# A change to a kernel

A Trainium2 kernel in raw Bass. Each change is traced through the code before it is run; then its result is given, and at the end why.

## The inputs

From the reference program:

~~~python
D_MODEL = 1024
BATCH = 1
SEQ = 256
DEPTH = 2
RNN_WIDTH = 1024
RNN_BLOCKS = 16
RNN_CONV = 4
LRU_C = 8.0
NSA_HEADS = 16
NSA_KV_HEADS = 4
HEAD_DIM = 64
GQA_REP = NSA_HEADS // NSA_KV_HEADS
CMP_BLOCK = 32
CMP_STRIDE = 16
CMP_HIDDEN = 128
SLC_BLOCK = 64
SLC_TOPK = 4
WINDOW = 256
Q_CHUNK = 64
FORCE_BONUS = 1.0e4
ROPE_THETA = 500000.0
ROPE_DIM = HEAD_DIM // 4
SC_WIDTH = D_MODEL
SC_CONV = 3
D_FF = 2816
FFN_CONV = 3
EPS = 1e-6
NEG = -1e30
AB_SPLITS = (RNN_WIDTH, RNN_WIDTH, NSA_HEADS * HEAD_DIM) + (NSA_KV_HEADS * HEAD_DIM,) * 6 + (3 * NSA_HEADS,)
AB_IN = sum(AB_SPLITS)
AB_MIX = RNN_WIDTH + NSA_HEADS * HEAD_DIM
GRID_W = 64
CTX_LEN = 256
MIX_W = D_MODEL
POOL_W = MIX_W // 2
POOL_GROUPS = 4
POOL_WINDOWS = (2, 4, 8, 16)
POOL_GC = POOL_W // POOL_GROUPS
MLA_HEADS = 8
QK_NOPE = 64
QK_ROPE = 32
V_HEAD = 64
Q_LORA = D_MODEL // 4
KV_LORA = D_MODEL // 4
IN_W = POOL_W + Q_LORA + KV_LORA + QK_ROPE
ROPE_AXIS = QK_ROPE // 2
ROPE_BASE = 10000.0
Q_BLOCK = 128
def setup_inputs(seed=0):
    out = dict(first_inputs(seed))
    for name, value in second_inputs(seed + 1).items():
        if name != "x":
            out[name + "_2"] = value
    return out
def setup_inputs(seed=0):
    import zlib
    import numpy as np
    out = dict(_drawn_inputs(seed))
    spreads = {}
    factors = {'norm_ffn_post': 3.023,
     'lru_b_r': 8.0,
     'lru_b_i': 6.581,
     'cmp_pe_k': 8.0,
     'cmp_pe_v': 7.321,
     'sc_conv_b': 5.784,
     'ffn_conv_b': 3.211,
     'ctx_2': 8.0,
     'c_ctx_2': 8.0,
     'ada_b_2': 3.625,
     'pool_scale_2': 50.67,
     'q_norm_2': 8.0,
     'q_up_2': 8.0,
     'kv_norm_2': 8.0,
     'kv_up_2': 5.479,
     'hy_conv_b_2': 8.0,
     'hy_fb1_2': 6.082,
     'hy_fb2_2': 5.454,
     'hy_fb3_2': 3.773,
     'hy_freq_2': 8.0}
    for name, (base, spread) in spreads.items():
        noise = np.random.default_rng([zlib.crc32(name.encode()), seed]).standard_normal(out[name].shape)
        drawn = base * np.exp(spread * noise) if base else spread * noise
        out[name] = __import__('jax').numpy.asarray(drawn.astype(out[name].dtype))
    for name, factor in factors.items():
        out[name] = (out[name] * factor).astype(out[name].dtype)
    return out
~~~

## The kernel

This version passes the check below. Parts that the changes do not touch are left out, as marked.

~~~python
import math
from contextlib import ExitStack
import numpy as np
import concourse.bass as bass
from concourse import mybir
F32 = mybir.dt.float32
U32 = mybir.dt.uint32
ALU = mybir.AluOpType
ACT = mybir.ActivationFunctionType
AX = mybir.AxisListType
P = 128
T = 256
D = 1024
KT = D // P
TILES = 32
CH = TILES * P
RING = 7
BANKS = 8
NEG = -1e30
HEADS, KVH, HD, REP = 16, 4, 64, 4
NCMP, CMPB, CMPS = 15, 32, 16
FF, FT = 2816, 22
# ... lines 23 to 29 stand in the diff
def column_plan():
    names = [("c", 8), ("c_ctx", 8), ("c2", 8), ("mod_b", 4 * 48),
             ("g_mix_pre", 16), ("g_mix_post", 16), ("g_ffn_pre", 16), ("g_ffn_post", 16),
             ("ab_conv_w", 32), ("ab_conv_b", 8), ("lru_b_r", 8), ("lru_b_i", 8), ("lru_lam", 8),
             ("pe_t", 32), ("sc_conv_w", 24), ("sc_conv_b", 8),
# ... lines 35 to 41 stand in the diff
        at += w
    return out, at
COL, NCOL = column_plan()
def const_plan():
# ... lines 46 to 52 stand in the diff
        at += w
    return out, at
CCOL, NCONST = const_plan()
def stage_list():
    s = ["D"] * 4
    s += [64, "D", "D", 64, "D", "D", 32, "D", 64, "D", 32, "D", 32, "D", 32, 32, 128]
# ... lines 59 to 65 left out
def chunk_plan():
    kinds, open_tiles, waiting = [], 0, 0
    for s in stage_list():
# ... lines 69 to 74 left out
        for _ in range(s):
# ... lines 76 to 78 left out
            if open_tiles == 0:
                kinds += ["D"] * waiting
                waiting = 0
    kinds += ["D"] * waiting
    return kinds
KINDS = chunk_plan()
# ... lines 85 to 87 left out
MOE_BASE = len(KINDS)
# ... lines 89 to 131 left out
def host_consts():
    c = np.zeros((P, NCONST), np.float32)
    def put(name, a):
        at, w = CCOL[name]
        assert a.shape[1] == w, name
        c[:a.shape[0], at:at + w] = a
# ... lines 138 to 154 left out
    tt = np.arange(T)[:, None]
# ... lines 156 to 161 left out
    rows = np.repeat(np.arange(T // 64, dtype=np.float32), 64)
# ... lines 163 to 170 left out
    put("kr_cos", kc)
    put("kr_sin", ks)
    put("kr_r", rotation(ROPE, kp))
    mc, ms = np.ones((96, T), np.float32), np.zeros((96, T), np.float32)
    mc[NOPE:], ms[NOPE:] = kc, ks
    put("mla_cos", mc)
# ... lines 177 to 182 stand in the diff
    t = np.arange(T)
    out = np.zeros((T, 4, T), np.float32)
    for g, w in enumerate((2, 4, 8, 16)):
        lo, hi = np.clip(t - w // 2, 0, T), np.clip(t + w // 2, 0, T)
        for a in range(T):
            out[lo[a]:hi[a], g, a] = np.float32(1.0) / np.float32(hi[a] - lo[a])
        out[t, g, t] -= 1.0
    return out
def hyena_tables():
# ... lines 192 to 196 left out
    lo, hi = math.log(1e-2) / 1.5, math.log(1e-2) / 0.3
    deltas = np.abs(np.linspace(lo, hi, D, dtype=np.float32))
    return z, np.exp(-t * deltas).astype(np.float32)
def host_layout(a):
    vec = np.zeros((P, NCOL), np.float32)
    def put(name, x):
        at, w = COL[name]
        assert x.shape[1] == w, (name, x.shape)
        vec[:x.shape[0], at:at + w] = x
# ... lines 206 to 219 left out
    put("hy_freq", a["hy_freq_2"][0][:, None])
    put("router", a["router_w_2"][0].reshape(KT, P, EXPERTS).transpose(1, 0, 2).reshape(P, -1))
    fw = np.zeros((64, 3 * 64), np.float32)
    fw[:33, :64] = a["hy_fw1_2"][0]
    fw[:, 64:128] = a["hy_fw2_2"][0]
    fw[:, 128:] = a["hy_fw3_2"][0]
# ... lines 226 to 232 stand in the diff
    w = a["ab_w_in"][0]
    off = np.cumsum([0, 1024, 1024, 1024] + [256] * 6 + [48])
    xr, gr, q, kc, vc, ks, vs, kw, vw, gl = (w[:, off[i]:off[i + 1]] for i in range(10))
    kcvc = np.concatenate([x[:, g * HD:(g + 1) * HD] for g in range(KVH) for x in (kc, vc)], 1)
    misc = [flat_tiles(gl.reshape(KT, P, 48).transpose(1, 0, 2).reshape(P, -1))]
# ... lines 238 to 283 left out
    n_chunks = MOE_BASE + EXPERTS * FEJ * 3
    stream = np.zeros((n_chunks, P, CH), np.float32)
# ... lines 286 to 291 left out
        stream[c] = blk.reshape(KT, P, 512).transpose(1, 0, 2).reshape(P, CH)
# ... lines 293 to 377 left out
class Count:
    def __init__(self, sems, bank_free):
        self.sems, self.bank_free, self.counts = sems, bank_free, {}
        self.sem = self.value = None
    def up(self, name):
        self.counts[name] = self.counts.get(name, 0) + 1
        self.sem, self.value = self.sems.sem(name), self.counts[name]
        return self.sem
    def frees(self, name, j=0):
        n = PRODUCT[name, j]
        self.sem, self.value = self.bank_free[n % BANKS], n // BANKS + 1
        return self.sem
def made(name, j=0):
    return PRODUCT[name, j] + 1
class Shared:
    def __init__(self, nc, ctx):
        self.nc, self.ctx, self.sems = nc, ctx, {}
    def sem(self, name):
        if name not in self.sems:
            self.sems[name] = self.ctx.enter_context(self.nc.semaphore(name))
        return self.sems[name]
    def sb(self, name, shape, dt=F32):
        return self.ctx.enter_context(self.nc.sbuf_tensor(name, shape, dt))
def build(nc, stream, vecs_d, consts_d, tables_d, x_d, ctx_d, out_d):
    with ExitStack() as ctx:
        s = Shared(nc, ctx)
        ring = s.sb("ring", [P, RING, CH])
        vecs = s.sb("vecs_sb", [P, NCOL])
        consts = s.sb("consts_sb", [P, NCONST])
        arena = s.sb("arena", [P, 7 * 2048])
        R = s.sb("R", [P, 3072])
        TMP = s.sb("TMP", [P, 2048])
        stage = s.sb("stage", [P, 2, 2, 260])
        mod_acc = s.sb("mod_acc", [P, 2, 512])
# ... lines 412 to 418 stand in the diff
        block = ctx.enter_context(nc.Block())
        def bank_of(name, j=0):
            return s.psum[:, PRODUCT[name, j] % BANKS, :]
# ... lines 422 to 428 left out
        def vec(name, i=0, n=1, rows=P):
            at = COL[name][0] + i
            return vecs[0:rows, at:at + n]
        def const(name, rows=P):
            at, w = CCOL[name]
            return consts[0:rows, at:at + w]
        X, H = feat(region(0)), feat(region(1))
# ... lines 436 to 438 left out
        XC, QRAW, QROT = feat(region(3)), feat(region(4)), feat(region(5))
        KCVC, KSKW = feat(region(3)), feat(R[:, 1024:2048])
# ... lines 441 to 481 left out
        moe_s = t4[:, 0:2, :]
        moe_h = t4[:, 2:4, :]
        moe_ht = region(3).rearrange("p (a n) -> p a n", a=4)[:, 0:2, :]
        TOK = region(4).rearrange("p (a n) -> p a n", a=2)
        XG = region(5)[:, 0:1024].rearrange("p (k t) -> p k t", t=P)
# ... lines 487 to 498 stand in the diff
        sines = TMP[0:64, 0:768].rearrange("p (j t) -> p j t", t=T)
        mstat = hyp[:, 16:64].rearrange("p (u c) -> p u c", c=3)
        modx = hyp[:, 64:80]
        comb_now = small[:, 304:306]
# ... lines 503 to 514 left out
        for j in range(4):
            for n in ("hx1", "hv", "hx0"):
# ... lines 517 to 523 stand in the diff
                for c in range(RING):
                    sp.wait_ge(s.sem(f"used{c}"), i)
                    src = stream[bass.ds(i * RING + c, 1), :, :].rearrange("a p n -> (a p) n")
                    sp.dma_start(ring[:, c, :], src).then_inc(s.sem(f"landed{c}"), 16)
            i = n_chunks // RING
# ... lines 529 to 543 stand in the diff
        @block.tensor
        def _(eng):
            state = {"tile": 0, "product": 0}
            read = []
            ident, ones = const("ident"), const("ones")
            def mm(out, lhsT, rhs, start=True, stop=True, signal=None):
# ... lines 550 to 554 left out
            def sign(ins, signal):
                if signal is not None:
                    ins.then_inc(s.sem(signal), 1)
                elif read:
                    ins.then_inc(s.sem(f"used{read.pop(0) % RING}"), 1)
# ... lines 560 to 566 left out
            def tiles(n=1, hold=False):
                t = state["tile"]
                c = P_CHUNKS[t // TILES]
                if t % TILES == 0:
                    eng.wait_ge(s.sem(f"landed{c % RING}"), 16 * (c // RING + 1))
# ... lines 572 to 591 left out
            def mod_sum():
# ... lines 593 to 596 left out
                eng.wait_ge(s.sem(f"used{c % RING}"), c // RING + 1)
# ... lines 598 to 600 left out
                for q in range(n):
                    acc = mod_acc[:, d % 2, :] if q < 4 else R[:, 512 * (d % 2):512 * (d % 2) + 512]
                    mm(b[:, q:q + 1], acc[:, (q % 4) * P:(q % 4 + 1) * P], ones[:, 0:1],
                       signal="product_ready" if q == n - 1 else None)
            def col_sums(name, j, src, ready, base, kt=KT, width=T):
                b = bank(name, j)
                for k in range(kt):
                    eng.wait_ge(s.sem(ready), base + k // 2 + 1)
# ... lines 609 to 619 left out
            def feed_forward(tag, mods_here, h_base):
# ... lines 621 to 624 left out
                        mod_sum()
                for j in range(4):
# ... lines 627 to 692 stand in the diff
                    ins.then_inc(s.sem(signal), 1)
            eng.wait_ge(s.sem("consts_loaded"), 48)
# ... lines 695 to 710 left out
            for j in range(4):
                eng.wait_ge(s.sem("conv_done"), j + 1)
                for name, w in (("r", w_r), ("i", w_i)):
                    b = bank(name, j)
                    for m in range(2):
                        k = 2 * j + m
                        mm(b[:, m * T:(m + 1) * T], w[:, k * P:(k + 1) * P], XC[:, k, :],
                           signal="product_ready" if m else None)
# ... lines 719 to 738 left out
            for j in range(6):
# ... lines 740 to 743 left out
                src = QRAW[:, 2 * j:2 * j + 2, :] if j < 4 else KSKW[:, 2 * (j - 4):2 * (j - 4) + 2, :]
# ... lines 745 to 749 left out
            for l in range(CMPB):
                for i in range(2):
                    rows = slice(64 * i, 64 * i + 64)
# ... lines 753 to 760 left out
            for g in range(KVH):
                mm(b[0:NCMP, g * HD:(g + 1) * HD], cmp_hid[:, 1, g * NCMP:(g + 1) * NCMP], vec("wv2", 0, HD),
                   signal="product_ready" if g == KVH - 1 else None)
            eng.wait_ge(*drained("cmp_o", 0))
            for a in range(2):
                scores = [bank("sc", 2 * a + half) for half in range(2)]
                for m in range(8):
                    for half in range(2):
                        rows = slice(64 * half, 64 * half + 64)
# ... lines 770 to 940 left out
            for j in range(3):
                rows = 33 if j == 0 else 64
# ... lines 943 to 948 left out
            for j in range(8):
                a, n = j // 4, j % 4
                mm(bank("filt", j), sines[0:64, 2, a * P:(a + 1) * P], wf[0:64, n * 512:(n + 1) * 512],
                   signal="product_ready")
# ... lines 953 to 956 left out
            for j in range(4):
                b = bank("wturn", j)
                eng.wait_ge(s.sem("w_ready"), j + 1)
                for i in range(4):
                    turn(b[:, i * P:(i + 1) * P], WF[:, 2 * j + i // 2, (i % 2) * P:(i % 2 + 1) * P],
                         signal="product_ready" if i == 3 else None)
# ... lines 963 to 999 left out
            for j in range(4):
                b = bank("tokens", j)
                for i in range(4):
                    m, a = 2 * j + i // 2, i % 2
                    turn(b[:, i * P:(i + 1) * P], H[:, m, a * P:(a + 1) * P],
                         signal="product_ready" if i == 3 else None)
            b = bank("places")
            eng.wait_ge(s.sem("chosen_ready"), 1)
            mm(b[:, 0:8], const("earlier"), chosen[:, 0, :])
            mm(b[:, 8:16], ones, chosen[:, 0, :], True, False)
            mm(b[:, 8:16], const("earlier"), chosen[:, 1, :], False, True)
            mm(b[:, 16:24], ones, chosen[:, 0, :], True, False)
            mm(b[:, 16:24], ones, chosen[:, 1, :], False, True, "product_ready")
# ... lines 1013 to 1027 stand in the diff
                         signal="product_ready" if i == 3 else None)
            col_sums("mean", 3, X, "z_ready", 12)
            col_sums("ssq", 11, SQ, "sq_ready", 44)
            assert state["product"] == len(PRODUCT), state["product"]
        @block.scalar
        def _(eng):
# ... lines 1034 to 1036 left out
            eng.dma_start(X, x_d).then_inc(s.sem("consts_loaded"), 16)
            eng.wait_ge(s.sem("consts_loaded"), 48)
            eng.wait_ge(s.sem("cleared"), 1)
            def f(out, in_, func=ACT.Copy, **kw):
                return eng.activation(out, in_, func, **kw)
            def halves(b):
                return feat(b)
            def pre_norm(n, layer, half, x_stage):
                for j in range(4):
                    if x_stage:
                        eng.wait_ge(s.sem("x1_ready"), 4 * (x_stage - 1) + j + 1)
                    f(SQ[:, 2 * j:2 * j + 2, :], X[:, 2 * j:2 * j + 2, :], ACT.Square).then_inc(own.up("sq_ready"), 1)
                eng.wait_ge(product_ready, made("ssq", 2 * n))
                b = bank_of("ssq", 2 * n)
                f(rstd[:, 0:T], b[:, 0:T], ACT.Sqrt, scale=1.0 / D, bias=eps_rms).then_inc(own.frees("ssq", 2 * n), 1)
# ... lines 1052 to 1055 left out
            def post_norm(n, name):
# ... lines 1057 to 1068 left out
                f(rstd[:, 0:T], b[:, 0:T], ACT.Sqrt, scale=1.0 / D, bias=eps_rms).then_inc(own.frees("ssq", n), 1)
# ... lines 1070 to 1076 left out
            def feed_forward(tag):
                for j in range(FT // 2):
                    if tag < 2:
# ... lines 1080 to 1083 left out
                        f(t4[:, 2 + j % 2, :], t4[:, j % 2, :], ACT.Silu).then_inc(own.up("silu"), 1)
# ... lines 1085 to 1172 left out
                    eng.wait_ge(s.sem("shifted"), u + 1)
# ... lines 1174 to 1259 left out
            for name, u in attention_order("mla", 2 * MH):
# ... lines 1261 to 1268 left out
                else:
                    h, a = u // 2, u % 2
                    rows = slice(64 * (h % 2), 64 * (h % 2) + 64)
                    f(MIXM[rows, 4 + h // 2, a * P:(a + 1) * P], b[0:VH, 0:P]).then_inc(own.frees(name, u), 1)
# ... lines 1273 to 1302 left out
            f(small[:, 264:266], small[:, 264:266], ACT.Exp).then_inc(own.up("top2_exp"), 1)
            for j in range(4):
                eng.wait_ge(product_ready, made("tokens", j))
                b = bank_of("tokens", j)
# ... lines 1307 to 1334 stand in the diff
            own = Count(s, bank_free)
            def tt(out, a, b, op=ALU.mult):
                return eng.tensor_tensor(out, a, b, op)
            def ts(out, a, s1, s2=None, op0=ALU.mult, op1=ALU.bypass):
                return eng.tensor_scalar(out, a, s1, s2, op0, op1)
            def stt(out, a, scalar, b, op0=ALU.mult, op1=ALU.add):
                return eng.scalar_tensor_tensor(out=out, in0=a, scalar=scalar, in1=b, op0=op0, op1=op1)
            def over(ap, n):
                return ap.unsqueeze(1).broadcast_to((ap.shape[0], n, ap.shape[1]))
            def along(ap, n):
                return ap.unsqueeze(2).broadcast_to((ap.shape[0], ap.shape[1], n))
            mods = [0, 0]
            def mod_read():
# ... lines 1348 to 1358 left out
                ts(small[:, 63:64], small[:, 0:1], 1.0).then_inc(own.up("mod_done"), 1)
            def mod_chunk():
# ... lines 1361 to 1365 left out
                eng.wait_ge(s.sem(f"landed{c % RING}"), 16 * (c // RING + 1))
# ... lines 1367 to 1382 left out
                ins.then_inc(s.sem(f"used{c % RING}"), 1)
                own.sem, own.value = s.sem(f"used{c % RING}"), c // RING + 1
# ... lines 1385 to 1583 left out
                eng.tensor_reduce(cstat[:, a, 0], cx[:, a], AX.X, ALU.max).then_inc(own.up("dve_step"), 1)
# ... lines 1585 to 1587 left out
                eng.tensor_reduce(cstat[:, a, 1], cx[:, a], AX.X, ALU.add).then_inc(own.up("dve_step"), 1)
# ... lines 1589 to 1607 left out
                eng.tensor_reduce(sstat[:, u, :, 0], x, AX.X, ALU.max, negate=True).then_inc(own.up("dve_step"), 1)
# ... lines 1609 to 1692 left out
                    eng.tensor_reduce(mstat[:, u, 0:1], b, AX.X, ALU.max, negate=True).then_inc(own.up("dve_step"), 1)
# ... lines 1694 to 1742 left out
            for half in range(2):
                for i in range(2):
# ... lines 1745 to 1758 left out
                        eng.tensor_copy(VS[0:1, 0, :], t4[0:1, 0, :]).then_inc(own.up("dve_step"), 1)
                        eng.tensor_copy(VS[0:1, 2, :], t4[0:1, 1, :]).then_inc(own.up("dve_step"), 1)
                        eng.wait_ge(own.sem, own.value)
                    ts(small[:, 63:64], small[:, 0:1], 1.0).then_inc(own.up("spectrum"), 1)
# ... lines 1763 to 1781 left out
            for a in range(2):
# ... lines 1783 to 1787 left out
                eng.tensor_copy(ids[:, e8], idx[:, a, :]).then_inc(own.up("dve_step"), 1)
                eng.wait_ge(own.sem, own.value)
                tt(gap[:, a:a + 1], top[:, 8 * a + 1:8 * a + 2], top[:, 8 * a:8 * a + 1], ALU.subtract).then_inc(own.up("dve_step"), 1)
                eng.wait_ge(own.sem, own.value)
            ts(small[:, 63:64], small[:, 0:1], 1.0).then_inc(own.up("top2"), 1)
            iota = vec("iota", 0, 8)
            for a in range(2):
                ts(chosen[:, a, :], iota, ids[:, 8 * a:8 * a + 1], None, ALU.is_equal).then_inc(own.up("dve_step"), 1)
                eng.wait_ge(own.sem, own.value)
                stt(chosen[:, a, :], iota, ids[:, 8 * a + 1:8 * a + 2], chosen[:, a, :], ALU.is_equal, ALU.add).then_inc(own.up("chosen_made"), 1)
                eng.wait_ge(own.sem, own.value)
            ts(small[:, 63:64], small[:, 0:1], 1.0).then_inc(own.up("chosen_ready"), 1)
            eng.memset(ACC, 0.0).then_inc(own.up("dve_step"), 1)
            eng.memset(table, 0.0).then_inc(own.up("dve_step"), 1)
            eng.wait_ge(s.sem("top2_exp"), 1)
            ts(den, gap, 1.0, None, ALU.add).then_inc(own.up("dve_step"), 1)
# ... lines 1804 to 1808 left out
            for a in range(2):
                ts(COMB[:, a, :], iota, ids[:, 8 * a:8 * a + 1], den[:, a:a + 1], ALU.is_equal, ALU.mult).then_inc(own.up("dve_step"), 1)
                ts(top[:, 8 * a:8 * a + 8], iota, ids[:, 8 * a + 1:8 * a + 2], gap[:, a:a + 1], ALU.is_equal, ALU.mult).then_inc(own.up("dve_step"), 1)
                eng.wait_ge(own.sem, own.value)
                tt(by_expert[:, 2 + a, :], COMB[:, a, :], top[:, 8 * a:8 * a + 8], ALU.add).then_inc(own.up("dve_step"), 1)
# ... lines 1814 to 1871 stand in the diff
    from concourse.bass_utils import run_bass_kernel_spmd
    a = {k: np.asarray(v) for k, v in inputs.items()}
    arrays = host_layout(a)
    nc = bacc.Bacc("TRN2", target_bir_lowering=False, num_devices=1, dynamic_dma_scratch_size=1024)
    aps = [nc.dram_tensor(f"in_{n}", v.shape, mybir.dt.from_np(v.dtype), kind="ExternalInput").ap()
# ... lines 1877 to 1882 left out
~~~

## The check

Each version is built for the chip and then run in the instruction-level simulator with its race detector on. The run must end, and the outputs must be finite and agree with the reference within bounds. A version can fail by a data race, a semaphore race, a deadlock, NaN or inf, wrong values, a read of memory that it has not written, or a refusal by the build. The simulator fills memory that was never written with NaN and refuses most reads of bytes that still belong to an earlier tile.

## Change 1, to the kernel above

~~~diff
--- before.py
+++ after.py
@@ -23,7 +23,14 @@
 MH, NOPE, ROPE, VH = 8, 64, 32, 64
 EXPERTS, FE = 8, 3584
 FEJ = FE // 512
-EXTRA = (2 * T - 1) // (P + 1)
+HALF = P // 2
+FULL = "full"
+SPLIT = "split"
+KIND = [FULL, SPLIT, FULL, SPLIT, FULL, SPLIT, SPLIT]
+BY_SIZE = [0, 4, 1, 5, 2, 6, 7, 3]
+ROOM = [P if r < 4 else HALF for r in BY_SIZE]
+LOOP_AT = len(KIND)
+EXTRA = 3
 NF = 512
 EPS_RMS, EPS_LN = 1e-6, 1e-5
 ALPHA = (2.0 * 2) ** 0.25
@@ -35,7 +42,8 @@
              ("ffn_conv_w", 2 * 3 * FT), ("ffn_conv_b", 2 * FT),
              ("ln_g", 32), ("ln_b", 32), ("pool_scale", 4), ("q_norm", 2), ("kv_norm", 2),
              ("hy_conv_w", 72), ("hy_conv_b", 24), ("hy_fb", 3), ("hy_freq", 1), ("hy_skip", 8),
-             ("router", 64), ("fw", 3 * 64), ("z_t", T), ("iota", EXPERTS), ("wk2", P), ("wv2", HD)]
+             ("router", 64), ("fw", 3 * 64), ("z_t", T), ("iota", EXPERTS), ("wk2", P), ("wv2", HD),
+             ("by_size", EXPERTS), ("room", EXPERTS), ("before", EXPERTS * EXPERTS), ("extra_no", EXTRA)]
     at, out = 0, {}
     for n, w in names:
         out[n] = (at, w)
@@ -46,7 +54,7 @@
     names = [("ident", P), ("ones", P), ("rope_r", P), ("rope_cos", T), ("rope_sin", T),
              ("causal", T), ("cmp_neg", 2 * NCMP), ("cmp_one", 2 * NCMP),
              ("mla_r", 96), ("mla_cos", T), ("mla_sin", T), ("kr_cos", T), ("kr_sin", T), ("kr_r", 32),
-             ("earlier", P), ("slots", P)]
+             ("earlier", P), ("slots", P), ("half_slots", P)]
     at, out = 0, {}
     for n, w in names:
         out[n] = (at, w)
@@ -177,6 +185,7 @@
     put("mla_sin", ms)
     put("earlier", np.triu(np.ones((P, P), np.float32), 1))
     put("slots", np.tile(np.arange(P, dtype=np.float32)[None], (P, 1)))
+    put("half_slots", np.tile(np.arange(HALF, dtype=np.float32)[None], (P, 2)))
     put("mla_r", rotation(96, [(NOPE + a, NOPE + b) for a, b in kp]))
     return c
 def pool_matrix():
@@ -226,7 +235,9 @@
     put("fw", fw)
     z, decay = hyena_tables()
     put("z_t", np.ascontiguousarray(z.T))
-    put("iota", np.tile(np.arange(EXPERTS, dtype=np.float32)[None], (P, 1)))
+    for n, row in (("iota", np.arange(EXPERTS)), ("by_size", BY_SIZE), ("room", ROOM),
+                   ("before", np.tril(np.ones((EXPERTS, EXPERTS)), -1).ravel()), ("extra_no", np.arange(EXTRA))):
+        put(n, np.tile(np.asarray(row, np.float32)[None], (P, 1)))
     put("wk2", np.concatenate([a["cmp_wk2"][0], a["cmp_wk2"][0]], 1))
     put("wv2", a["cmp_wv2"][0])
     tiles = []
@@ -412,7 +423,8 @@
         modv = s.sb("modv", [P, 4, 48])
         small = s.sb("small", [P, 512])
         idx = s.sb("idx", [P, 2, 8], U32)
-        items = s.sb("items", [P, 5], mybir.dt.int32)
+        items = s.sb("items", [P, 2 + EXPERTS + EXTRA], mybir.dt.int32)
+        scratch = s.sb("scratch", [P, 560])
         s.psum = ctx.enter_context(nc.psum_tensor("psum", [P, BANKS, 512], F32))
         product_ready = s.sem("product_ready")
         bank_free = [s.sem(f"bank_free{i}") for i in range(BANKS)]
@@ -487,12 +499,15 @@
         YG = region(5)[:, 1024:2048]
         sel = region(6)[:, 0:256].rearrange("p (a n) -> p a n", a=2)
         sel_t = region(6)[:, 256:512]
-        by_expert = small[:, 306:346].rearrange("p (c e) -> p c e", c=5)
-        table = small[:, 346:406].rearrange("p (i c) -> p i c", c=5)
-        chosen = small[:, 408:424].rearrange("p (a e) -> p a e", a=2)
-        over_full, rank, hot = small[:, 424:432], small[:, 432:441], small[:, 442:450]
-        picked = small[:, 450:490].rearrange("p (c e) -> p c e", c=5)
-        head = small[:, 490:495]
+        by_expert = small[:, 306:354].rearrange("p (c e) -> p c e", c=6)
+        table = small[:, 354:426].rearrange("p (i c) -> p i c", c=6)
+        chosen = small[:, 426:442].rearrange("p (a e) -> p a e", a=2)
+        size_key, order, over_full = small[:, 442:450], small[:, 450:458], small[:, 458:466]
+        before, head = small[:, 466:474], small[:, 474:487]
+        larger = scratch[:, 0:64].rearrange("p (i e) -> p i e", e=EXPERTS)
+        at_place = scratch[:, 64:128].rearrange("p (i e) -> p i e", e=EXPERTS)
+        picked = scratch[:, 128:512].rearrange("p (i c e) -> p i c e", c=6, e=EXPERTS)
+        shifted = scratch[:, 512:560].rearrange("p (i c) -> p i c", c=6)
         place_now = small[:, 496:498]
         lat_sq = region(6)
         kr_raw, kr_tmp = t4[:, 2, :], t4[:, 3, :]
@@ -517,7 +532,7 @@
                 staged(n, j)
         @block.sync
         def _(sp):
-            n_chunks = stream.shape[0]
+            n_chunks = MOE_BASE
             for c in range(RING):
                 sp.dma_start(ring[:, c, :], stream[c]).then_inc(s.sem(f"landed{c}"), 16)
             with sp.Fori(1, n_chunks // RING) as i:
@@ -529,15 +544,21 @@
             for c in range(n_chunks % RING):
                 sp.wait_ge(s.sem(f"used{c}"), i)
                 sp.dma_start(ring[:, c, :], stream[i * RING + c]).then_inc(s.sem(f"landed{c}"), 16)
+            def expert_weights(e, item):
+                for k in range(3 * FEJ):
+                    c = MOE_BASE + k
+                    sp.wait_ge(s.sem(f"used{c % RING}"), (3 * FEJ // RING) * item + c // RING)
+                    src = stream[bass.ds(e * (3 * FEJ) + (MOE_BASE + k), 1), :, :].rearrange("a p n -> (a p) n")
+                    sp.dma_start(ring[:, c % RING, :], src).then_inc(s.sem(f"landed{c % RING}"), 16)
+            sp.wait_ge(s.sem("order_ready"), 1)
+            with sp.Fori(0, EXPERTS) as x:
+                e = sp.value_load(items[0:1, bass.ds(x + 2, 1)], min_val=0, max_val=EXPERTS - 1)
+                expert_weights(e, x)
             sp.wait_ge(s.sem("items_ready"), 1)
             n_extra = sp.value_load(items[0:1, 1:2], min_val=0, max_val=EXTRA)
             with sp.If(n_extra > 0), sp.Fori(0, n_extra) as x:
-                e = sp.value_load(items[0:1, bass.ds(x + 2, 1)], min_val=0, max_val=EXPERTS - 1)
-                for k in range(3 * FEJ):
-                    c = n_chunks + k
-                    sp.wait_ge(s.sem(f"used{c % RING}"), (3 * FEJ // RING) * x + (c // RING))
-                    src = stream[bass.ds(e * (3 * FEJ) + (MOE_BASE + k), 1), :, :].rearrange("a p n -> (a p) n")
-                    sp.dma_start(ring[:, c % RING, :], src).then_inc(s.sem(f"landed{c % RING}"), 16)
+                e = sp.value_load(items[0:1, bass.ds(x + (2 + EXPERTS), 1)], min_val=0, max_val=EXPERTS - 1)
+                expert_weights(e, x + EXPERTS)
             sp.wait_ge(s.sem("x2_ready"), 32)
             sp.dma_start(out_d, X).then_inc(s.sem("stored"), 16)
             sp.wait_ge(s.sem("stored"), 16)
@@ -627,66 +648,86 @@
                     pair_down(tag, j)
                     if (j == 0 and mods_here >= 11) or (j == 1 and mods_here == 12):
                         mod_sum()
-            def gather(i):
-                eng.wait_ge(s.sem("sel_made"), i + 1)
+            def gather(made):
+                eng.wait_ge(s.sem("sel_made"), made)
                 for h in range(2):
                     for k in range(4):
                         for a in range(2):
                             m = 4 * h + k
                             mm_plain(s.psum[:, 6 + h, k * P:(k + 1) * P], TOK[:, a, m * P:(m + 1) * P],
                                      sel[:, a, :], a == 0, a == 1, "moe_gathered" if k == 3 and a else None)
-            def expert(e):
+            lo, hi = slice(0, HALF), slice(HALF, P)
+            def expert(x, base, kind):
+                def upto(per_item, more):
+                    return per_item * x + (per_item * base + more)
                 def landed(k):
                     c = MOE_BASE + k
-                    eng.wait_ge(s.sem(f"landed{c % RING}"), 3 * 16 * e + 16 * (c // RING + 1))
+                    eng.wait_ge(s.sem(f"landed{c % RING}"), upto(3 * 16, 16 * (c // RING + 1)))
                     return ring[:, c % RING, :], f"used{c % RING}"
                 for q in range(FEJ + 2):
                     if q < FEJ:
                         if q == 0:
-                            eng.wait_ge(s.sem("moe_acc"), 4 * e + 2)
+                            eng.wait_ge(s.sem("moe_acc"), upto(4, 2))
                         elif q == 1:
-                            eng.wait_ge(s.sem("moe_acc"), 4 * e + 4)
+                            eng.wait_ge(s.sem("moe_acc"), upto(4, 4))
                         else:
-                            eng.wait_ge(s.sem("moe_turned"), FEJ * e + q - 1)
+                            eng.wait_ge(s.sem("moe_turned"), upto(FEJ, q - 1))
                         for i in range(2):
                             w, used = landed(expert_chunk(i, q))
+                            b = s.psum[:, 2 * (q % 2) + i, :]
                             for k in range(KT):
                                 if q == 0 and i == 0 and k % 4 == 0:
-                                    eng.wait_ge(s.sem("moe_xg"), 2 * e + k // 4 + 1)
-                                last = k == KT - 1
-                                mm_plain(s.psum[:, 2 * (q % 2) + i, :], XG[:, k, :],
-                                         w[:, k * 512:(k + 1) * 512], k == 0, last,
-                                         ("moe_gu" if i else used) if last else None)
+                                    eng.wait_ge(s.sem("moe_xg"), upto(2, k // 4 + 1))
+                                first, last = k == 0, k == KT - 1
+                                signal = ("moe_gu" if i else used) if last else None
+                                if kind is FULL:
+                                    mm_plain(b, XG[:, k, :], w[:, k * 512:(k + 1) * 512], first, last, signal)
+                                else:
+                                    mm_plain(b[lo, 0:T], XG[:, k, lo], w[:, k * 512:k * 512 + T], first, last, None)
+                                    mm_plain(b[hi, 0:T], XG[:, k, hi], w[:, k * 512 + T:(k + 1) * 512], first, last, signal)
                     if q == 0:
                         eng.transpose(s.psum[:, 6, 0:P], sel[:, 0, :], ident).then_inc(s.sem(used), 1)
                         eng.transpose(s.psum[:, 6, P:2 * P], sel[:, 1, :], ident).then_inc(s.sem("sel_turned"), 1)
                     if 1 <= q <= FEJ:
                         u = q - 1
-                        eng.wait_ge(s.sem("moe_h"), FEJ * e + u + 1)
-                        for f in range(4):
+                        eng.wait_ge(s.sem("moe_h"), upto(FEJ, u + 1))
+                        turns = 4 if kind is FULL else 2
+                        for f in range(turns):
                             ins = eng.transpose(s.psum[:, 2 * (u % 2), f * P:(f + 1) * P],
                                                 moe_h[:, u % 2, f * P:(f + 1) * P], ident)
                             if f == 0 and q < FEJ:
                                 ins.then_inc(s.sem(used), 1)
-                            if f == 3:
+                            if f == turns - 1:
                                 ins.then_inc(s.sem("moe_t"), 1)
                     if q >= 2:
                         u = q - 2
                         w, used_down = landed(expert_chunk(2, u))
-                        eng.wait_ge(s.sem("moe_turned"), FEJ * e + u + 1)
+                        ht = moe_ht[:, u % 2, :]
+                        eng.wait_ge(s.sem("moe_turned"), upto(FEJ, u + 1))
                         for f in range(4):
-                            for n in range(2):
-                                mm_plain(s.psum[:, 4 + n, :], moe_ht[:, u % 2, f * P:(f + 1) * P],
-                                         w[:, f * D + n * 512:f * D + (n + 1) * 512], u == 0 and f == 0,
-                                         u == FEJ - 1 and f == 3, used_down if f == 3 and n else None)
-                eng.wait_ge(s.sem("sel_t_ready"), e + 1)
-                gather(e + 1)
+                            first, last = u == 0 and f == 0, u == FEJ - 1 and f == 3
+                            left, right = w[:, f * D:f * D + 512], w[:, f * D + 512:(f + 1) * D]
+                            if kind is FULL:
+                                h = ht[:, f * P:(f + 1) * P]
+                                mm_plain(s.psum[:, 4, :], h, left, first, last, None)
+                                mm_plain(s.psum[:, 5, :], h, right, first, last, used_down if f == 3 else None)
+                            else:
+                                h = ht[:, (f % 2) * P + (f // 2) * HALF:(f % 2) * P + (f // 2 + 1) * HALF]
+                                mm_plain(s.psum[lo, 4, :], h, left, first, last, None)
+                                mm_plain(s.psum[hi, 4, :], h, right, first, last, used_down if f == 3 else None)
+                eng.wait_ge(s.sem("sel_t_ready"), upto(1, 1))
+                gather(upto(1, 2))
                 for a in range(2):
                     for n in range(2):
                         if a == 0:
-                            eng.wait_ge(s.sem("moe_y"), 2 * e + n + 1)
-                        mm_plain(s.psum[:, 2 * a + n, :], sel_t[:, a * P:(a + 1) * P],
-                                 YG[:, n * 512:(n + 1) * 512], True, True, "moe_out")
+                            eng.wait_ge(s.sem("moe_y"), upto(2, n + 1))
+                        if kind is FULL:
+                            mm_plain(s.psum[:, 2 * a + n, :], sel_t[:, a * P:(a + 1) * P],
+                                     YG[:, n * 512:(n + 1) * 512], True, True, "moe_out")
+                        else:
+                            rows = (lo, hi)[n]
+                            mm_plain(s.psum[:, 2 * a + n, :], sel_t[rows, a * P:(a + 1) * P],
+                                     YG[rows, 0:512], True, True, "moe_out")
             def mm_plain(out, lhsT, rhs, start, stop, signal):
                 ins = eng.matmul(out, lhsT, rhs, start=start, stop=stop)
                 if signal:
@@ -1013,15 +1054,17 @@
             for n in range(PRODUCT["places", 0] - BANKS + 1, PRODUCT["places", 0] + 1):
                 eng.wait_ge(s.sem(f"bank_free{n % BANKS}"), n // BANKS + 1)
             eng.wait_ge(s.sem("items_ready"), 1)
-            n_items = eng.value_load(items[0:1, 0:1], min_val=EXPERTS, max_val=EXPERTS + EXTRA)
-            gather(0)
-            with eng.Fori(0, n_items) as e:
-                expert(e)
-            eng.wait_ge(s.sem("moe_xg"), 2 * n_items + 2)
+            n_tail = eng.value_load(items[0:1, 0:1], min_val=1, max_val=1 + EXTRA)
+            gather(1)
+            for i in range(LOOP_AT):
+                expert(0, i, KIND[i])
+            with eng.Fori(0, n_tail) as x:
+                expert(x, LOOP_AT, FULL)
+            eng.wait_ge(s.sem("moe_xg"), 2 * n_tail + (2 * LOOP_AT + 2))
             for j in range(4):
                 b = bank("moeturn", j)
                 if j == 0:
-                    eng.wait_ge(s.sem("moe_acc"), 4 * n_items + 4)
+                    eng.wait_ge(s.sem("moe_acc"), 4 * n_tail + (4 * LOOP_AT + 4))
                 for i in range(4):
                     m, a = 2 * j + i // 2, i % 2
                     turn(b[:, i * P:(i + 1) * P], ACC[:, a, m * P:(m + 1) * P],
@@ -1307,28 +1350,38 @@
                 f(TOK[:, :, 256 * j:256 * (j + 1)].rearrange("p a (m c) -> p m a c", c=P),
                   b.rearrange("p (m a c) -> p m a c", a=2, c=P)).then_inc(own.frees("tokens", j), 1)
             eng.wait_ge(s.sem("items_ready"), 1)
-            n_items = eng.value_load(items[0:1, 0:1], min_val=EXPERTS, max_val=EXPERTS + EXTRA)
-            for h in range(2):
-                eng.wait_ge(s.sem("moe_gathered"), h + 1)
-                f(XG[:, 4 * h:4 * h + 4, :], s.psum[:, 6 + h, :].rearrange("p (k t) -> p k t", t=P)).then_inc(s.sem("moe_xg"), 1)
-            with eng.Fori(0, n_items) as e:
+            n_tail = eng.value_load(items[0:1, 0:1], min_val=1, max_val=1 + EXTRA)
+            def gathered(first):
+                for h in range(2):
+                    eng.wait_ge(s.sem("moe_gathered"), first + h)
+                    f(XG[:, 4 * h:4 * h + 4, :], s.psum[:, 6 + h, :].rearrange("p (k t) -> p k t", t=P)).then_inc(s.sem("moe_xg"), 1)
+            def expert(x, base, kind):
+                def upto(per_item, more):
+                    return per_item * x + (per_item * base + more)
+                n = 512 if kind is FULL else T
                 for q in range(FEJ + 1):
                     if q < FEJ:
-                        eng.wait_ge(s.sem("moe_gu"), FEJ * e + q + 1)
-                        f(moe_s[:, q % 2, :], s.psum[:, 2 * (q % 2), :], ACT.Silu).then_inc(s.sem("moe_silu"), 1)
+                        eng.wait_ge(s.sem("moe_gu"), upto(FEJ, q + 1))
+                        f(moe_s[:, q % 2, 0:n], s.psum[:, 2 * (q % 2), 0:n], ACT.Silu).then_inc(s.sem("moe_silu"), 1)
                     if q == 0:
-                        eng.wait_ge(s.sem("sel_turned"), e + 1)
+                        eng.wait_ge(s.sem("sel_turned"), upto(1, 1))
                         f(sel_t, s.psum[:, 6, 0:T]).then_inc(s.sem("sel_t_ready"), 1)
                     if q >= 1:
-                        eng.wait_ge(s.sem("moe_t"), FEJ * e + q)
-                        f(moe_ht[:, (q - 1) % 2, :], s.psum[:, 2 * ((q - 1) % 2), :]).then_inc(s.sem("moe_turned"), 1)
+                        eng.wait_ge(s.sem("moe_t"), upto(FEJ, q))
+                        f(moe_ht[:, (q - 1) % 2, 0:n], s.psum[:, 2 * ((q - 1) % 2), 0:n]).then_inc(s.sem("moe_turned"), 1)
                 c = MOE_BASE + 3 * FEJ - 1
-                eng.wait_ge(s.sem(f"used{c % RING}"), 3 * e + (c // RING + 1))
-                for n in range(2):
-                    f(YG[:, n * 512:(n + 1) * 512], s.psum[:, 4 + n, :]).then_inc(s.sem("moe_y"), 1)
-                for h in range(2):
-                    eng.wait_ge(s.sem("moe_gathered"), 2 * e + 3 + h)
-                    f(XG[:, 4 * h:4 * h + 4, :], s.psum[:, 6 + h, :].rearrange("p (k t) -> p k t", t=P)).then_inc(s.sem("moe_xg"), 1)
+                eng.wait_ge(s.sem(f"used{c % RING}"), upto(3, c // RING + 1))
+                if kind is FULL:
+                    for n in range(2):
+                        f(YG[:, n * 512:(n + 1) * 512], s.psum[:, 4 + n, :]).then_inc(s.sem("moe_y"), 1)
+                else:
+                    f(YG[:, 0:512], s.psum[:, 4, :]).then_inc(s.sem("moe_y"), 2)
+                gathered(upto(2, 3))
+            gathered(1)
+            for i in range(LOOP_AT):
+                expert(0, i, KIND[i])
+            with eng.Fori(0, n_tail) as x:
+                expert(x, LOOP_AT, FULL)
             layer_norm(3, "moeturn", 3, 40)
         @block.vector
         def _(eng):
@@ -1814,58 +1867,90 @@
             eng.tensor_copy(by_expert[:, 4, :], iota).then_inc(own.up("dve_step"), 1)
             eng.wait_ge(product_ready, made("places"))
             b = bank_of("places")
-            places = by_expert[:, 0:2, :]
-            stt(places, b[:, 0:16].rearrange("p (a e) -> p a e", a=2), 1.0, chosen, ALU.add, ALU.mult).then_inc(own.up("dve_step"), 1)
-            ts(over_full, b[:, 16:24], float(P), None, ALU.is_gt).then_inc(own.frees("places"), 1)
-            eng.wait_ge(own.sem, own.value)
+            places, held = by_expert[:, 0:2, :], by_expert[:, 5, :]
+            eng.tensor_copy(held, b[:, 16:24]).then_inc(own.up("dve_step"), 1)
+            stt(size_key, b[:, 16:24], float(EXPERTS), iota, ALU.mult, ALU.subtract).then_inc(own.up("dve_step"), 1)
+            stt(places, b[:, 0:16].rearrange("p (a e) -> p a e", a=2), 1.0, chosen, ALU.add, ALU.mult).then_inc(own.frees("places"), 1)
+            eng.wait_ge(own.sem, own.value)
+            eng.wait_ge(s.sem("dve_step"), own.counts["dve_step"])
+            tt(larger, over(size_key, EXPERTS), along(size_key, EXPERTS), ALU.is_gt).then_inc(own.up("dve_step"), 1)
             ts(places, places, -1.0, None, ALU.add).then_inc(own.up("dve_step"), 1)
-            eng.memset(rank[:, 0:1], 0.0).then_inc(own.up("dve_step"), 1)
-            eng.wait_ge(own.sem, own.value)
-            for e in range(EXPERTS):
-                tt(rank[:, e + 1:e + 2], rank[:, e:e + 1], over_full[:, e:e + 1], ALU.add).then_inc(own.up("dve_step"), 1)
-                eng.wait_ge(own.sem, own.value)
-            eng.tensor_copy(table[:, 0:EXPERTS, :], by_expert.rearrange("p c e -> p e c")).then_inc(own.up("dve_step"), 1)
-            for x in range(EXTRA):
-                stt(hot, rank[:, 0:EXPERTS], float(x), over_full, ALU.is_equal, ALU.mult).then_inc(own.up("dve_step"), 1)
-                eng.wait_ge(own.sem, own.value)
-                tt(picked, by_expert, over(hot, 5)).then_inc(own.up("dve_step"), 1)
-                eng.wait_ge(own.sem, own.value)
-                eng.tensor_reduce(table[:, EXPERTS + x, :], picked, AX.X, ALU.add).then_inc(own.up("dve_step"), 1)
-                eng.wait_ge(own.sem, own.value)
-            second = table[:, EXPERTS:EXPERTS + EXTRA, 0:2]
-            ts(second, second, -float(P), None, ALU.add).then_inc(own.up("dve_step"), 1)
-            ts(head[:, 0:1], rank[:, EXPERTS:EXPERTS + 1], float(EXPERTS), None, ALU.add).then_inc(own.up("dve_step"), 1)
-            ts(head[:, 1:2], rank[:, EXPERTS:EXPERTS + 1], 1.0).then_inc(own.up("dve_step"), 1)
-            ts(head[:, 2:2 + EXTRA], table[:, EXPERTS:EXPERTS + EXTRA, 4], 1.0).then_inc(own.up("dve_step"), 1)
-            eng.wait_ge(own.sem, own.value)
-            eng.tensor_copy(items[:, :], head).then_inc(own.up("items_ready"), 1)
-            for a in range(2):
-                ins = ts(sel[:, a, :], const("slots"), table[:, 0, a:a + 1], None, ALU.is_equal)
-            ins.then_inc(s.sem("sel_made"), 1)
+            eng.wait_ge(own.sem, own.value)
+            eng.tensor_reduce(order, larger, AX.X, ALU.add).then_inc(own.up("dve_step"), 1)
+            eng.wait_ge(own.sem, own.value)
+            tt(at_place, over(order, EXPERTS), along(vec("by_size", 0, EXPERTS), EXPERTS), ALU.is_equal).then_inc(own.up("dve_step"), 1)
+            eng.wait_ge(own.sem, own.value)
+            tt(picked, at_place.unsqueeze(2).broadcast_to((P, EXPERTS, 6, EXPERTS)),
+               by_expert.unsqueeze(1).broadcast_to((P, EXPERTS, 6, EXPERTS))).then_inc(own.up("dve_step"), 1)
+            eng.wait_ge(own.sem, own.value)
+            eng.tensor_reduce(table[:, 0:EXPERTS, :], picked, AX.X, ALU.add).then_inc(own.up("dve_step"), 1)
+            eng.wait_ge(own.sem, own.value)
+            eng.tensor_copy(items[:, 2:2 + EXPERTS], table[:, 0:EXPERTS, 4]).then_inc(own.up("order_ready"), 1)
+            def choose(kind, place):
+                for a in range(2):
+                    ins = ts(sel[:, a, :], const("slots" if kind is FULL else "half_slots"), place[:, a:a + 1],
+                             None, ALU.is_equal)
+                ins.then_inc(s.sem("sel_made"), 1)
+            choose(KIND[0], table[:, 0, 0:2])
+            room = vec("room", 0, EXPERTS)
+            tt(over_full, table[:, 0:EXPERTS, 5], room, ALU.is_gt).then_inc(own.up("dve_step"), 1)
+            eng.tensor_copy(shifted, table[:, 0:EXPERTS, :]).then_inc(own.up("dve_step"), 1)
+            eng.wait_ge(own.sem, own.value)
+            tt(shifted[:, :, 0:2], shifted[:, :, 0:2], along(room, 2), ALU.subtract).then_inc(own.up("dve_step"), 1)
+            tt(larger, over(over_full, EXPERTS), vec("before", 0, EXPERTS * EXPERTS).rearrange("p (i e) -> p i e", e=EXPERTS)).then_inc(own.up("dve_step"), 1)
+            eng.wait_ge(own.sem, own.value)
+            eng.tensor_reduce(before, larger, AX.X, ALU.add).then_inc(own.up("dve_step"), 1)
+            eng.tensor_reduce(head[:, 1:2], over_full, AX.X, ALU.add).then_inc(own.up("dve_step"), 1)
+            eng.wait_ge(own.sem, own.value)
+            hot = at_place[:, 0:EXTRA, :]
+            tt(hot, over(before, EXTRA), along(vec("extra_no", 0, EXTRA), EXPERTS), ALU.is_equal).then_inc(own.up("dve_step"), 1)
+            ts(head[:, 0:1], head[:, 1:2], 1.0, None, ALU.add).then_inc(own.up("dve_step"), 1)
+            eng.wait_ge(own.sem, own.value)
+            tt(hot, hot, over(over_full, EXTRA)).then_inc(own.up("dve_step"), 1)
+            eng.wait_ge(own.sem, own.value)
+            tt(picked[:, 0:EXTRA, :, :], hot.unsqueeze(2).broadcast_to((P, EXTRA, 6, EXPERTS)),
+               shifted.rearrange("p i c -> p c i").unsqueeze(1).broadcast_to((P, EXTRA, 6, EXPERTS))).then_inc(own.up("dve_step"), 1)
+            eng.wait_ge(own.sem, own.value)
+            eng.tensor_reduce(table[:, EXPERTS:EXPERTS + EXTRA, :], picked[:, 0:EXTRA, :, :], AX.X, ALU.add).then_inc(own.up("dve_step"), 1)
+            eng.wait_ge(own.sem, own.value)
+            eng.tensor_copy(items[:, 0:2], head[:, 0:2]).then_inc(own.up("dve_step"), 1)
+            eng.tensor_copy(items[:, 2 + EXPERTS:2 + EXPERTS + EXTRA], table[:, EXPERTS:EXPERTS + EXTRA, 4]).then_inc(own.up("dve_step"), 1)
+            eng.wait_ge(own.sem, own.value)
+            ts(small[:, 63:64], small[:, 0:1], 1.0).then_inc(own.up("items_ready"), 1)
             ts(small[:, 63:64], small[:, 0:1], 1.0).then_inc(s.sem("moe_acc"), 4)
             eng.wait_ge(s.sem("moe_acc"), 4)
             eng.wait_ge(s.sem("items_ready"), 1)
-            n_items = eng.value_load(items[0:1, 0:1], min_val=EXPERTS, max_val=EXPERTS + EXTRA)
-            with eng.Fori(0, n_items) as e:
+            n_tail = eng.value_load(items[0:1, 0:1], min_val=1, max_val=1 + EXTRA)
+            def expert(x, base, kind, next_kind):
+                looped = base == LOOP_AT
+                def upto(per_item, more):
+                    return per_item * x + (per_item * base + more)
+                n = 512 if kind is FULL else T
                 for q in range(FEJ):
-                    eng.wait_ge(s.sem("moe_silu"), FEJ * e + q + 1)
-                    tt(moe_h[:, q % 2, :], moe_s[:, q % 2, :], s.psum[:, 2 * (q % 2) + 1, :]).then_inc(s.sem("moe_h"), 1)
+                    eng.wait_ge(s.sem("moe_silu"), upto(FEJ, q + 1))
+                    tt(moe_h[:, q % 2, 0:n], moe_s[:, q % 2, 0:n], s.psum[:, 2 * (q % 2) + 1, 0:n]).then_inc(s.sem("moe_h"), 1)
                     if q == 0:
-                        eng.tensor_copy(place_now, table[:, bass.ds(e + 1, 1), 0:2].rearrange("p a b -> p (a b)")).then_inc(s.sem("place_now"), 1)
-                        eng.tensor_copy(comb_now, table[:, bass.ds(e, 1), 2:4].rearrange("p a b -> p (a b)")).then_inc(s.sem("comb_now"), 1)
-                        eng.wait_ge(s.sem("place_now"), e + 1)
-                        eng.wait_ge(s.sem("sel_turned"), e + 1)
-                        for a in range(2):
-                            ins = ts(sel[:, a, :], const("slots"), place_now[:, a:a + 1], None, ALU.is_equal)
-                        ins.then_inc(s.sem("sel_made"), 1)
-                        eng.wait_ge(s.sem("sel_made"), e + 2)
-                eng.wait_ge(s.sem("comb_now"), e + 1)
+                        place, comb = table[:, base + 1, 0:2], table[:, base, 2:4]
+                        if looped:
+                            eng.tensor_copy(place_now, table[:, bass.ds(x + (base + 1), 1), 0:2].rearrange("p a b -> p (a b)")).then_inc(s.sem("place_now"), 1)
+                            eng.tensor_copy(comb_now, table[:, bass.ds(x + base, 1), 2:4].rearrange("p a b -> p (a b)")).then_inc(s.sem("comb_now"), 1)
+                            eng.wait_ge(s.sem("place_now"), x + 1)
+                            place, comb = place_now, comb_now
+                        eng.wait_ge(s.sem("sel_turned"), upto(1, 1))
+                        choose(next_kind, place)
+                        eng.wait_ge(s.sem("sel_made"), upto(1, 2))
+                if looped:
+                    eng.wait_ge(s.sem("comb_now"), x + 1)
                 for a in range(2):
                     for n in range(2):
-                        eng.wait_ge(s.sem("moe_out"), 4 * e + 2 * a + n + 1)
+                        eng.wait_ge(s.sem("moe_out"), upto(4, 2 * a + n + 1))
                         part = ACC[:, a, n * 512:(n + 1) * 512]
-                        stt(part, s.psum[:, 2 * a + n, :], comb_now[:, a:a + 1], part).then_inc(s.sem("moe_acc"), 1)
-                eng.wait_ge(s.sem("moe_acc"), 4 * e + 8)
+                        stt(part, s.psum[:, 2 * a + n, :], comb[:, a:a + 1], part).then_inc(s.sem("moe_acc"), 1)
+                eng.wait_ge(s.sem("moe_acc"), upto(4, 8))
+            for i in range(LOOP_AT):
+                expert(0, i, KIND[i], KIND[i + 1] if i + 1 < LOOP_AT else FULL)
+            with eng.Fori(0, n_tail) as x:
+                expert(x, LOOP_AT, FULL, FULL)
             layer_norm(3)
 def kernel(**inputs):
     import concourse.bacc as bacc
~~~

### Trace

1. Hunks in order.
- Constants: `KIND`, `BY_SIZE`, `ROOM`, `LOOP_AT` = 7, `EXTRA` = 3.
- `vecs` +83 columns, `consts` +128 (`half_slots`), with their host fills.
- `items` 13 int32; new `scratch` [P, 560].
- `small` re-cut 306:487; four views in `scratch`.
- SP: prefetch stops at `MOE_BASE`; experts load after `order_ready`, extras after `items_ready`.
- PE: `gather(made)`; SPLIT matmuls on `lo`/`hi` in banks 0–4; seven static items, then a loop of `n_tail`.
- ACT: widths 256 or 512, `moe_y` +2.
- DVE: size ranking, `table`, `choose`, static `place`/`comb`.

2. Does SBUF fit? Bytes per partition: ring 114688, arena 57344, R 12288, TMP 8192, stage 4160, mod_acc 4096, modv 768, small 2048, idx 64, items 52, scratch 2240, rstd 2048, vecs 1559×4 = 6236, consts 2748×4 = 10992. Total 225216. The Trainium skill, "SBUF — State Buffer", gives 224 KiB = 229376; less the 1024 scratch, 228352. Spare: about 3,000.

3. Views. `by_expert` 306:354 = 6×8; `table` 354:426 = 12×6; `chosen` 426:442; `head` ends at 487, below `place_now` at 496. `scratch` = 64+64+384+48 = 560. The loop's last trip, x = 3, reads row x+8 = 11, inside the table and zeroed by `eng.memset(table, 0.0)`. The places of `den`, `top`, `ids`, `COMB` are left out.

4. Ranking. `size_key` = 8·count − e, all distinct. `larger[i,e]` = key[e] > key[i], so `order` is a permutation of 0..7. `at_place[i,e]` = (order[e] == by_size[i]) has one 1 per row. `ROOM` = 128, 64, 128, 64, 128, 64, 64, 128, which matches `KIND` plus FULL for item 7. `before[i]` counts overfull items e < i; `hot[x,i]` picks the x-th, and `shifted` "p c i" lines up with `picked`'s last axis.

5. Can more than three items overflow? There are 512 assignments. Four small: 8×65 = 520. One large, three small: 129+6×65 = 519. Two and two: 258+4×65 = 518. Three and one: 387+130 = 517. Four large: 516. Each exceeds 512, so `EXTRA` = 3 holds. The largest remainder is 256−128 = 128, one FULL item. Unchosen places, −1 − room, match no slot. An unused zero row puts every token in slot 0, a finite sum that only the final, uncomputed gather takes.

6. DVE read after write. `held`, `size_key`, `places` are followed by the wait on the bank semaphore and by `wait_ge(s.sem("dve_step"), own.counts["dve_step"])`, which also covers `by_expert` rows 2–4. Every later stage ends in `wait_ge(own.sem, own.value)`. `larger`, `at_place` (as `hot`) and `picked` are rewritten only after their readers were waited on. `head[:, 0:1]` is waited on before `items[:, 0:2]`, and `items_ready` follows the wait on both copies. No byte of `scratch` is read unwritten.

7. SP against `items`. It reads columns x+2 = 2..9 after `order_ready`, raised by the copy that writes them. DVE later writes 0:2 and 10:13, disjoint bytes, read only after `items_ready`.

8. Ring counts. Chunk `MOE_BASE`+21·item+k shares slot c%7, since 21 = 3×7, and has c//7 + 3·item earlier tenants: the `used` wait. PE waits `landed` ≥ 48·item + 16(c//7+1). Items 0, 4, 7 give offsets 0, 192, 336; extra x = 0 is item 8 on SP and x = 1 with base 7 on PE, both 384. In SPLIT each chunk still gets one `used`: the last `hi` matmul for i = 0, the `sel` transpose or turn f = 0 for i = 1, the f = 3 `hi` matmul for down. With `turns` = 2, `used` sits on f = 0 and `moe_t` on f = 1. `order_ready` depends on `places`, made before any expert chunk is needed, so no cycle forms.

9. SPLIT values. `half_slots` repeats 0..63, so `XG[..., hi]` equals `XG[..., lo]`. `b[lo]` holds features 0:256 of the chunk, `b[hi]` 256:512. Turn f gives row p, column 128f+64·half+slot = feature 256·half+128f+p. Down tile f wants features 128f+p: f = 1 reads columns 128:192, f = 2 reads 64:128 (half 1, turn 0, feature 256+p), f = 3 reads 192:256. All agree. `YG[lo]` is output 0:512, `YG[hi]` is 512:1024, and `sel_t[hi]` repeats `sel_t[lo]`, so n = 1 scatters the right half.

10. Do two open groups in one bank clear each other? `b[lo, 0:T]` and `b[hi, 0:T]` both set `start` at k = 0; likewise bank 4. The Trainium skill, "PSUM — Partial Sum Buffer", states that the first matmul clears bits only on the quadrants it writes, that column tiles may share a bank, and warns that different row tiles may not. `lo` is quadrants 0–1, `hi` 2–3: independent. ACT and DVE read columns 0:256 of banks 0–3 and all of bank 4, written on all 128 partitions.

11. The row-tile warning, for the scatter. Rows `lo` go to banks 0 and 2, rows `hi` to banks 1 and 3; `lhsT` and `rhs` both start at partition 0 or both at 64. Earlier readers are cleared by `moe_turned` ≥ 7i+7 and `moe_h` ≥ 7i+7; the next writers wait `moe_acc` ≥ 4i+2 and 4i+4 of their own item. No bank takes two row tiles at once.

12. Signals on the last of a pair. The Trainium skill, "TensorE: Matmul & The Clock Gate", states that matmuls finish in program order, so the `hi` signal covers the `lo` write.

13. `moe_y`. Item 0 raises 1, 2; item 1 waits 3 and 4, and one activation moves the count from 2 to 4. The next increment needs item 2's `used`, behind those waits, so one instruction alone meets both. Bank 4 is rewritten only after them.

14. `sel`. Item i gathers at `sel_made` ≥ i+2; DVE rewrites `sel` after `sel_turned` ≥ i+1. `next_kind` for i = 0, 5, 6 is SPLIT, SPLIT, FULL, as PE expects. `place_now` and `comb_now` count only in the loop: x+1. Final waits with `n_tail` = 1: `moe_xg` 18 = 2+2×8, `moe_acc` 36 = 4+4×8, both reached.

15. Weighing. No printed line gives a fault. The riskiest new access is the pair of interleaved groups in one bank, closed by the disjoint quadrants of `b[lo, 0:T]` and `b[hi, 0:T]`; next is the scatter, closed by `s.psum[:, 2 * a + n, :]` with `rows = (lo, hi)[n]`. Residual risk lies in the build's handling of fp32 column tiles and registers, then in views left out. The forecast is a pass.

Verdict before the run: it passes the check (chance of passing: 77 in 100).

### Result

The version failed with a data race.

~~~text
RaceCondition: Single-core race (core 0)
WRITE(small) without proper synchronization with prior op WRITE(small) which is DVE instruction #1498, but this WRITE is only synchronized with DVE instructions through #1497.
Prior Instruction I-12296 : DVE TensorScalarPtr wait:S[dve_step]>=889 out=[dt.float32@small_set+63:[[512, 128], [1, 1]]] in=[dt.float32@small_set:[[512, 128], [1, 1]], 1] op0=AluOpType.mult reverse0=False op1=AluOpType.bypass reverse1=False apply_transpose=False is_tensor_scalar_addr=False is_scalar_tensor_tensor=False is_tensor_tensor_scan=False negate_second_output=False  update:S[items_ready]++1
Current Instruction I-12297 : DVE TensorScalarPtr out=[dt.float32@small_set+63:[[512, 128], [1, 1]]] in=[dt.float32@small_set:[[512, 128], [1, 1]], 1] op0=AluOpType.mult reverse0=False op1=AluOpType.bypass reverse1=False apply_transpose=False is_tensor_scalar_addr=False is_scalar_tensor_tensor=False is_tensor_tensor_scan=False negate_second_output=False  update:S[moe_acc]+=4
  F
~~~

## Why change 1 failed

Another version passed the same check. Against the failing version:

~~~diff
--- before.py
+++ after.py
@@ -1913,10 +1913,9 @@
             eng.wait_ge(own.sem, own.value)
             eng.tensor_reduce(table[:, EXPERTS:EXPERTS + EXTRA, :], picked[:, 0:EXTRA, :, :], AX.X, ALU.add).then_inc(own.up("dve_step"), 1)
             eng.wait_ge(own.sem, own.value)
-            eng.tensor_copy(items[:, 0:2], head[:, 0:2]).then_inc(own.up("dve_step"), 1)
             eng.tensor_copy(items[:, 2 + EXPERTS:2 + EXPERTS + EXTRA], table[:, EXPERTS:EXPERTS + EXTRA, 4]).then_inc(own.up("dve_step"), 1)
             eng.wait_ge(own.sem, own.value)
-            ts(small[:, 63:64], small[:, 0:1], 1.0).then_inc(own.up("items_ready"), 1)
+            eng.tensor_copy(items[:, 0:2], head[:, 0:2]).then_inc(own.up("items_ready"), 1)
             ts(small[:, 63:64], small[:, 0:1], 1.0).then_inc(s.sem("moe_acc"), 4)
             eng.wait_ge(s.sem("moe_acc"), 4)
             eng.wait_ge(s.sem("items_ready"), 1)
~~~

The change put two VectorE instructions with the same output next to each other:

`ts(small[:, 63:64], small[:, 0:1], 1.0).then_inc(own.up("items_ready"), 1)`
`ts(small[:, 63:64], small[:, 0:1], 1.0).then_inc(s.sem("moe_acc"), 4)`

The first is I-12296, which waits for `dve_step` >= 889 and raises `items_ready`. The second is I-12297, which carries no wait. It is therefore synchronized only through #1497, while the earlier write of `small_set+63` is #1498. The wait on `items_ready` comes after both writes.

The deciding rule comes from the message: two VectorE writes of the same bytes need a wait or an explicit drain between them, even though both are on one engine. The Trainium skill, "PSUM — Partial Sum Buffer", calls the VectorE queue strict FIFO. Its page "VectorE: DVE Perf Modes" warns of a same-engine read after write and does not cover write after write. The message is stricter than both pages.

Before the change, `items_ready` rode on `eng.tensor_copy(items[:, :], head)`, so the `moe_acc` marker had no such neighbour. The repair restores this: `items_ready` rides on the copy into `items[:, 0:2]`, after the wait that covers the other copy. The duplicate write is removed, not masked, and the signal still covers both copies.

By the code only the checker objects: both instructions write the same value, read `small[:, 0:1]`, and no printed line reads column 63. This is not run on a chip.

The trace in hindsight. Step 6 stood at the place and stopped one line early: "`items_ready` follows the wait on both copies". It treated the added `ts(small[:, 63:64], ...)` as a pure signal and never listed its output. Its title, "DVE read after write", shows that write after write was not sought here, and "Every later stage ends in `wait_ge(own.sem, own.value)`" is false for this stage. The diff prints the added marker directly above the unchanged `moe_acc` marker, with the same output and no wait between them. Comparing the added line with its next neighbour would have shown it. The printed `top2` marker has waits before the `chosen_ready` marker, which marks the contrast.

Step 15 then concluded "No printed line gives a fault" and ranked two PSUM accesses first, then the build's handling of column tiles and registers and the views left out; VectorE ordering was not among its risks. The sums of steps 3, 5, 8 and 14 recount correctly, and the SPLIT code stands unchanged in the passing version. The trace named no second fault.

To carry over. When a change adds an instruction only to raise a semaphore, list the bytes it writes and compare them with the instructions before and after it on the same engine. Two VectorE markers that write one dummy cell with no wait or explicit drain between them are reported as a race.
